# A change to a kernel

A Trainium2 kernel in raw Bass for eight cores. Each change is traced through the code before it is run; then its result is given, and at the end why.

## The inputs

From the reference program:

~~~python
D_MODEL = 1024
BATCH = 2
SEQ = 8192
DEPTH = 4
N_MIXERS = 3
N_META = 16
RMS_EPS = 1e-6
N_HEADS = 16
N_KV_HEADS = 4
HEAD_DIM = 64
GROUP = N_HEADS // N_KV_HEADS
WINDOW = 128
BLOCK = 128
N_BUCKETS = 32
MAX_DISTANCE = 128
CONV_WIDTH = 3
POOL_WINDOWS = (2, 4, 8, 16)
N_POOL_GROUPS = len(POOL_WINDOWS)
POOL_GROUP_DIM = D_MODEL // N_POOL_GROUPS
D_FF = ((8 * D_MODEL + 3 * 256 - 1) // (3 * 256)) * 256
N_ATTN = len(range(0, DEPTH, N_MIXERS))
N_CONV = len(range(1, DEPTH, N_MIXERS))
N_POOL = len(range(2, DEPTH, N_MIXERS))
kernel_name = "hybrid_swa_sink_shortconv_pool_decoder"
def setup_inputs(seed: int = 0) -> dict:
    key = jax.random.key(seed)
    ks = jax.random.split(key, 20)
    f32 = jnp.float32
    qkv_out = (N_HEADS + 2 * N_KV_HEADS) * HEAD_DIM
    nrm = lambda k, shape, s: jax.random.normal(k, shape, f32) * s
    return {
        "x": nrm(ks[0], (BATCH, SEQ, D_MODEL), 1.0),
        "meta_tokens": nrm(ks[1], (N_META, D_MODEL), 1.0),
        "rel_bias_table": nrm(ks[2], (N_BUCKETS, N_HEADS), 0.5),
        "norm_mix": 1.0 + nrm(ks[3], (DEPTH, D_MODEL), 0.02),
        "norm_ffn": 1.0 + nrm(ks[4], (DEPTH, D_MODEL), 0.02),
        "norm_final": 1.0 + nrm(ks[5], (D_MODEL,), 0.02),
        "attn_w_qkv": nrm(ks[6], (N_ATTN, D_MODEL, qkv_out), D_MODEL ** -0.5),
        "attn_b_qkv": nrm(ks[7], (N_ATTN, qkv_out), 0.02),
        "attn_w_o": nrm(ks[8], (N_ATTN, N_HEADS * HEAD_DIM, D_MODEL), (N_HEADS * HEAD_DIM) ** -0.5),
        "attn_b_o": nrm(ks[9], (N_ATTN, D_MODEL), 0.02),
        "attn_sinks": nrm(ks[10], (N_ATTN, N_HEADS), 1.0),
        "conv_w_in": nrm(ks[11], (N_CONV, D_MODEL, 3 * D_MODEL), D_MODEL ** -0.5),
        "conv_w": nrm(ks[12], (N_CONV, CONV_WIDTH, D_MODEL), CONV_WIDTH ** -0.5),
        "conv_w_out": nrm(ks[13], (N_CONV, D_MODEL, D_MODEL), D_MODEL ** -0.5),
        "pool_w": nrm(ks[14], (N_POOL, N_POOL_GROUPS, POOL_GROUP_DIM, POOL_GROUP_DIM), POOL_GROUP_DIM ** -0.5),
        "pool_scale": 1.0 + nrm(ks[15], (N_POOL, D_MODEL), 0.1),
        "ffn_w_gate": nrm(ks[16], (DEPTH, D_MODEL, D_FF), D_MODEL ** -0.5),
        "ffn_w_up": nrm(ks[17], (DEPTH, D_MODEL, D_FF), D_MODEL ** -0.5),
        "ffn_w_down": nrm(ks[18], (DEPTH, D_FF, D_MODEL), D_FF ** -0.5),
    }
~~~

## The kernel

This version passes the check below. Parts that the changes do not touch are left out, as marked.

~~~python
import os
import numpy as np
import concourse.bass as bass
import concourse.mybir as mybir
from concourse.bass_utils import run_bass_kernel_spmd
F32 = mybir.dt.float32
BF16 = mybir.dt.bfloat16
AF = mybir.ActivationFunctionType
ALU = mybir.AluOpType
D = 1024
KC = 8
DFF = 2816
FC = 22
NMETA = 16
# ... lines 15 to 21 left out
RING_ELEMS = 2048
NSLOT = 6
class _Rec:
    def __getattr__(self, name):
        def f(*a, **kw):
            return (name, a, kw)
        return f
_I = _Rec()
# ... lines 30 to 34 left out
class Prog:
# ... lines 36 to 46 left out
    def op(self, eng, fn, reads=(), writes=(), inc=True, dma=None):
# ... lines 48 to 63 left out
        for d in (raw, war):
            for k, v in d.items():
                if k == eng and (eng == "pe" or dma is not None):
                    continue
                if seen.get(k, 0) < v:
                    seen[k] = v
                    waits.append((k, v))
# ... lines 71 to 86 left out
        self.q[eng].append((waits, fn, incinfo))
        return tok
    def alias(self, old_bufs, new_bufs):
        toks = []
        for o in old_bufs:
            if o.lw is not None:
                toks.append(o.lw)
            toks.extend(o.rd)
        for n in new_bufs:
            n.rd.extend(toks)
    def emit(self, nc, final_waits):
        sems = {}
        for k in list(self.cnt.keys()):
            sems[k] = nc.alloc_semaphore("s_" + str(k).replace(" ", "").replace("'", "").replace("(", "").replace(")", "").replace(",", "_"))
        qmap = {"pe": "tensor", "act": "scalar", "dve": "vector", "pool": "gpsimd", "sp": "sync"}
        with nc.Block() as block:
            for eng in self.ENGS:
                lst = self.q[eng]
                fw = final_waits if eng == "sp" else ()
# ... lines 106 to 133 left out
LEFT = 144
XT = LEFT + 144 + CHUNK
NLAYER = 4
NPASS = 3
PASS = (
    dict(c0=0, n=800, tiles=((0, 416), (416, 384)), b0=-3, hb=(-2, 10)),
    dict(c0=800, n=640, tiles=((0, 320), (320, 320)), b0=4, hb=(10, 20)),
    dict(c0=1440, n=768, tiles=((0, 384), (384, 384)), b0=9, hb=(20, 32)),
)
NT = 800
LAST_TILES0 = ((160, 320), (480, 320))
NVS = 8
# ... lines 146 to 148 left out
def _keys(c0, c1, g=32):
    return range(c0 // g, (c1 - 1) // g + 1)
def _hbcol(p, j):
# ... lines 152 to 159 stand in the diff
    for cost, step in main:
        step()
        done += cost
        while i < n and (i + 1) * total <= done * n * 1.0001:
            side[i]()
            i += 1
    while i < n:
        side[i]()
        i += 1
def build():
    nc = bass.Bass("TRN2", target_bir_lowering=False)
    P = Prog()
    B = P.buf
    def din(name, shape):
        return nc.dram_tensor(name, list(shape), F32, kind="ExternalInput").ap()
    x_d = din("x", [128, KC, XT])
# ... lines 176 to 187 left out
    eb_d = din("bias_band", [128, 2 * 4 * 512])
    ebf_d = din("bias_first", [128, 4 * 256])
# ... lines 190 to 197 left out
    def sb(name, shape, dt=F32):
        return nc.alloc_sbuf_tensor("sb_" + name, list(shape), dt)
    h = sb("h", [128, KC, HCOLS])
    abm_raw = sb("abm", [128, KC * NT], BF16)
    abm = abm_raw[:].rearrange("p (k t) -> p k t", k=KC)
    abf = sb("abf", [128, KC, NT], BF16)
    qt_raw = sb("qt", [128, KC * NT], BF16)
    qt = qt_raw[:].rearrange("p (k t) -> p k t", k=KC)
    gbf_raw = sb("gbf", [128, 8 * NT], BF16)
    gbf = gbf_raw[:].rearrange("p (k t) -> p k t", k=8)
    abl = gbf_raw[:, 0:KC * 160].rearrange("p (k t) -> p k t", k=KC)
# ... lines 209 to 213 left out
    ring = sb("ring", [128, NSLOT, RING_ELEMS], BF16)
# ... lines 215 to 219 left out
    eb = sb("eb", [128, 2 * 4 * 512])
    ebm = sb("ebm", [64, 256])
# ... lines 222 to 233 left out
    ebf = scr[:, 0:1024]
    xl = scr[:, 1024:1024 + KC * LEFT].rearrange("p (k t) -> p k t", k=KC)
# ... lines 236 to 239 left out
    NPT = 4
# ... lines 241 to 244 left out
    yf = [r[:, 0:KC * 384 * 2].bitcast(F32).rearrange("p (k w) -> p k w", k=KC) for r in (abm_raw, qt_raw)]
    ps = [nc.alloc_psum_tensor("ps%d" % i, [128, 512], F32) for i in range(8)]
    psb = [B("ps", i) for i in range(8)]
    def gcol(kind, l):
        i = {"mix": l, "ffn": 4 + l, "fin": 8}[kind]
        return gam[:, i * KC:(i + 1) * KC]
    def hk(k, c0, c1):
        return [B("h", k, i) for i in _keys(c0, c1)]
    def tk(name, k, c0, c1):
        return [B(name, k, i) for i in _keys(c0, c1)]
    def tall(name, c0=0, c1=NT):
        return [B(name, k, i) for k in range(KC) for i in _keys(c0, c1)]
# ... lines 257 to 263 left out
    def nxt(name, pool=(0, 1)):
        i = rot.get(name, 0)
        rot[name] = i + 1
        return pool[i % len(pool)]
    def sload(dst, src, sem, *keys):
        bs = [B(*k) for k in keys]
        P.op("sp", _I.dma_start(out=dst, in_=src), writes=bs, dma=sem)
        return bs
    claim("scr", [B("ebf"), B("xl")])
    sload(gam[:], gam_d, "s0", ("gam",))
# ... lines 274 to 285 stand in the diff
    for r in (SINK_ROW, 64 + SINK_ROW):
# ... lines 287 to 301 stand in the diff
    P.op("dve", _I.memset(kt[:], 0.0), writes=[b for pr in range(2) for b in ktk(pr, 0, KTC)])
    P.op("dve", _I.memset(va[:, 0, :], 0.0), writes=[B("va", 0)])
    P.op("dve", _I.memset(vbe[:], 0.0), writes=[B("vbe", s) for s in range(NVS)])
    P.op("dve", _I.memset(vbo[:], 0.0), writes=[B("vbo", s) for s in range(NVS)])
    P.op("dve", _I.memset(zcar[:], 0.0), writes=[B("zcar", c) for c in range(KC)])
    P.op("dve", _I.memset(acar[:], 0.0), writes=[B("acar", c) for c in range(KC)])
# ... lines 308 to 315 stand in the diff
        st = {}
        def square(k):
# ... lines 318 to 345 left out
        steps = [lambda k=k: square(k) for k in range(KC + 1)] + [root]
        if dst is not None:
            steps += [lambda k=k: scale(k) for k in range(KC)]
        return steps, st
    def h_tile(p, t):
# ... lines 351 to 367 stand in the diff
        steps = []
        for t in out_tiles(l, p):
            src, keys = h_tile(p, t)
            steps += norm_steps(src, keys, t[1], gcol("ffn", l), lambda k, t=t: abf[:, k, t[0]:t[0] + t[1]],
                                lambda k, t=t: tk("abf", k, t[0], t[0] + t[1]))[0]
        return steps
    def h_add(p, t, m, bank, scalar_ap=None, mult=False, rd=()):
        c0 = PASS[p]["c0"] + t[0]
        n = t[1]
        dst = h[:, m, c0:c0 + n]
        keys = hk(m, c0, c0 + n)
        if scalar_ap is None:
            P.op("dve", _I.tensor_tensor(out=dst, in0=ps[bank][:, 0:n], in1=dst, op=ALU.add),
                 reads=[psb[bank]] + keys, writes=keys)
        else:
            P.op("dve", _I.scalar_tensor_tensor(out=dst, in0=ps[bank][:, 0:n], scalar=scalar_ap, in1=dst,
                                                op0=(ALU.mult if mult else ALU.add), op1=ALU.add),
                 reads=[psb[bank]] + keys + list(rd), writes=keys)
    MAIN6 = (0, 1, 2, 3, 4, 5)
# ... lines 387 to 392 stand in the diff
                                 rhs=src[:, k, t[0]:t[0] + t[1]], start=(k == 0), stop=(k == nk - 1)),
                 reads=[B("ring", s)] + tk(sname, k, t[0], t[0] + t[1]), writes=[psb[bank]], inc=(k == nk - 1))
    FGRP = ((0, 8), (8, 7), (15, 7))
    def ffn_gu(l, p, g):
        steps = []
        j0, nj = FGRP[g]
        slot = {}
        def step(jj, ti, t):
            if ti == 0:
# ... lines 402 to 408 stand in the diff
            P.op("act", _I.activation(out=sgt[:, si, 0:n], in_=ps[bg][:, 0:n], func=AF.Silu),
                 reads=[psb[bg]], writes=[B("sgt", si)])
            P.op("dve", _I.tensor_tensor(out=gbf[:, jj, t[0]:t[0] + n], in0=ps[bu][:, 0:n], in1=sgt[:, si, 0:n], op=ALU.mult),
                 reads=[psb[bu], B("sgt", si)], writes=tk("gbf", jj, t[0], t[0] + n))
        for jj in range(nj):
# ... lines 414 to 420 stand in the diff
        tiles = out_tiles(l, p)
# ... lines 422 to 428 stand in the diff
        if tile_major:
            order.sort(key=lambda x: x[1])
        for m, ti in order:
            t = tiles[ti]
            steps.append((nj * t[1], lambda m=m, ti=ti, t=t: step(m, ti, t)))
        return steps
    def proj_out(l, p, kind, j):
        steps = []
        tiles = out_tiles(l, p)
        if kind == 2:
            slot = {}
            def pstep(m, t):
# ... lines 441 to 447 stand in the diff
                                         rhs=qt[:, m // 2 * 2 + cc, t[0]:t[0] + t[1]], start=(cc == 0), stop=(cc == 1)),
                         reads=[B("ring", s)] + tk("qt", m // 2 * 2 + cc, t[0], t[0] + t[1]), writes=[psb[bank]], inc=(cc == 1))
                h_add(p, t, m, bank, scalar_ap=psc[:, m:m + 1], mult=True, rd=[B("psc")])
            for t in tiles:
                for m in range(KC):
                    steps.append((2 * t[1], lambda m=m, t=t: pstep(m, t)))
            return steps
        w_d = ao_d[j] if kind == 0 else co_d
        slot = {}
# ... lines 457 to 463 stand in the diff
            else:
                h_add(p, t, m, bank)
        for t in tiles:
            for m in range(KC):
                steps.append((KC * t[1], lambda m=m, t=t: step(m, t)))
        return steps
    def bcast_last(ap, n):
        return bass.AP(ap.tensor, ap.offset, [list(d) for d in ap.ap] + [[0, n]])
    def kcol(p, pos):
        b = pos // 128
        return 192 * (b - PASS[p]["b0"]) + 64 + pos - 128 * b
    def vslot(p, b):
        return b - PASS[p]["b0"]
# ... lines 477 to 487 stand in the diff
                    sr = bcast_last(srow.rearrange("p (v g) -> p v g", v=4), 64)
                    dst = eb[r:r + 1, par * 2048:(par + 1) * 2048].rearrange("p (v c x) -> p v c x", v=4, c=2)[:, :, 1, :]
                    P.op("act", _I.activation(out=dst.rearrange("p v (g q) -> p v g q", g=4), in_=sr, func=AF.Exp),
                         reads=[B("sinkst", r), B("eb")], writes=[B("eb")])
                    P.op("act", _I.activation(out=ebf[r:r + 1, :].rearrange("p (v g q) -> p v g q", v=4, g=4), in_=sr, func=AF.Exp),
                         reads=[B("sinkst", r), B("ebf")], writes=[B("ebf")])
                if l == 0:
                    r = SINK_ROW
# ... lines 496 to 502 stand in the diff
                P.op("dve", _I.tensor_copy(out=kt[:, :, 64:192], in_=kt[:, :, c:c + 128]),
                     reads=[b for pr in range(2) for b in ktk(pr, c, c + 128)],
                     writes=[b for pr in range(2) for b in ktk(pr, 64, 192)])
                P.op("dve", _I.tensor_copy(out=va[:, 0, :], in_=va[:, nb - 1, :]),
                     reads=[B("va", nb - 1)], writes=[B("va", 0)])
        steps.append((0, prelude))
        slot = {}
# ... lines 510 to 516 stand in the diff
                 reads=[psb[bank], B("attb")], writes=tk("qt", c, t[0], t[0] + t[1]))
# ... lines 518 to 524 stand in the diff
                    P.op("pe", _I.matmul(ps[bank][:, 0:LEFT], lhsT=ring[:, slot["k"], off:off + 128], rhs=abl[:, k, 0:LEFT],
                                         start=(k == 0), stop=(k == KC - 1)),
                         reads=[B("ring", slot["k"]), B("abl")], writes=[psb[bank]], inc=(k == KC - 1))
                a, n, pos = 0, LEFT, -LEFT - 144
            else:
                group(bank, t[1], slot["k"], pr * KC * 128, abm, "abm", t)
                a, n, pos = 0, t[1], PASS[p]["c0"] + t[0] - (NMETA + 144)
                if p == 0 and t[0] == 0:
                    src = ps[bank][:, 0:NMETA]
                    src = bass.AP(src.tensor, src.offset, [list(src.ap[0]), [0, NVS + 1], [1, NMETA]])
# ... lines 535 to 539 left out
            while a < n:
                c = kcol(p, pos)
                if pos % 128 == 0 and n - a >= 128:
# ... lines 543 to 545 left out
                    src = ps[bank][:, a:a + nb * 128].rearrange("p (b t) -> p b t", b=nb)
                    keys = [x for i in range(nb) for x in ktk(pr, c + 192 * i, c + 192 * i + 128)]
                    w = nb * 128
                else:
                    w = min(n - a, 128 - pos % 128)
                    dst, src, keys = kt[:, pr, c:c + w], ps[bank][:, a:a + w], ktk(pr, c, c + w)
                P.op("act", _I.activation(out=dst, in_=src, func=AF.Identity, bias=attb[:, j, 8 + pr:9 + pr], scale=1.0),
                     reads=[psb[bank], B("attb")], writes=keys)
                a, pos = a + w, pos + w
        def vmm(lhs, lkeys, r0, rows):
# ... lines 556 to 562 stand in the diff
                     reads=[B("ring", s)] + lkeys(k), writes=[psb[bank]], inc=(k == KC - 1))
            return bank
        def vmeta():
            bank = vmm(lambda k: abm[:, k, 0:NMETA], lambda k: tk("abm", k, 0, NMETA), 0, NMETA)
            P.op("dve", _I.tensor_tensor(out=vm[:], in0=ps[bank][0:NMETA, 0:256], in1=attbv[0:NMETA, j, :], op=ALU.add),
                 reads=[psb[bank], B("attbv")], writes=[B("vm")])
            src = bass.AP(vm[:].tensor, vm[:].offset, [list(vm[:].ap[0]), [0, NVS], [1, 256]])
            P.op("dve", _I.tensor_copy(out=vbe[0:NMETA, :, :], in_=src), reads=[B("vm")], writes=[B("vbe", s) for s in range(NVS)])
            P.op("dve", _I.tensor_copy(out=vbo[64:64 + NMETA, :, :], in_=src), reads=[B("vm")], writes=[B("vbo", s) for s in range(NVS)])
        def vstep(b):
            r0, rows = 0, 128
            if l == 0 and p == 0 and b < -1:
                if b == -3:
                    r0, rows, c = 96, 32, 0
                else:
                    c = 32
                bank = vmm(lambda k: abl[:, k, c:c + rows], lambda k: [B("abl")], r0, rows)
            else:
                c = 160 + 128 * b if p == 0 else 128 * (b - PASS[p]["b0"] - 1)
                bank = vmm(lambda k: abm[:, k, c:c + 128], lambda k: tk("abm", k, c, c + 128), 0, 128)
            s = vslot(p, b)
            P.op("dve", _I.tensor_tensor(out=va[r0:r0 + rows, s, :], in0=ps[bank][r0:r0 + rows, 0:256],
                                         in1=attbv[r0:r0 + rows, j, :], op=ALU.add),
                 reads=[psb[bank], B("attbv")], writes=[B("va", s)])
        def vspread(s0, s1):
            if s1 <= s0:
                return
            P.op("dve", _I.tensor_copy(out=vbo[0:64, s0:s1, :], in_=va[64:128, s0:s1, :]),
# ... lines 591 to 607 stand in the diff
            steps.append((2048, lambda b=b: vstep(b)))
# ... lines 609 to 615 stand in the diff
            items += [(-3, pr, 16, 16) for pr in range(2)]
        j0, j1 = PASS[p]["hb"]
        if p == 0 and l > 0:
# ... lines 619 to 624 stand in the diff
            jb, pr, qc, nq = it
            st = {"it": it}
            W = 4 * nq
            sb_ = [nxt("S", SBANKS), nxt("S", SBANKS)]
# ... lines 629 to 635 stand in the diff
                cols = (kcol(p, 64 * (jb - 1)), kcol(p, 64 * (jb - 2)))
            for ch in range(2):
                for hf in range(2):
                    w = ktap(hf, pr, cols[ch])
                    rk = ktk(pr, cols[ch], cols[ch] + 128)
                    P.op("pe", _I.matmul(ps[sb_[hf]][:, ch * 256:ch * 256 + W].rearrange("p (g q) -> p g q", g=4), lhsT=w,
                                         rhs=qt[hf * 64:(hf + 1) * 64, 4 * pr:4 * pr + 4, qc:qc + nq], start=True, stop=True),
                         reads=rk + [x for c in range(4) for x in tk("qt", 4 * pr + c, qc, qc + nq)],
                         writes=[psb[sb_[hf]]], inc=(ch == 1))
            for hf in range(2):
                kv = 2 * pr + hf
# ... lines 647 to 652 stand in the diff
                e0 = (par * 4 + kv) * 512
                def mul(r0, r1, c0, c1, tab, tkey, scalar=None):
                    if scalar is None:
                        P.op("dve", _I.tensor_tensor(out=Pt[r0:r1, pb[hf], c0:c1], in0=ps[bank][r0:r1, c0:c1], in1=tab, op=ALU.mult),
                             reads=[psb[bank], B(tkey)], writes=[B("Pt", pb[hf])])
                    else:
                        P.op("dve", _I.scalar_tensor_tensor(out=Pt[r0:r1, pb[hf], c0:c1], in0=ps[bank][r0:r1, c0:c1],
                                                            scalar=flags[r0:r1, 1:2], in1=tab, op0=ALU.mult, op1=ALU.mult),
                             reads=[psb[bank], B(tkey), B("flags")], writes=[B("Pt", pb[hf])])
# ... lines 662 to 674 left out
                else:
                    src = ps[bank][:, 0:512].rearrange("p (c w) -> p c w", c=2)
                    dst = Pt[:, pb[hf], :].rearrange("p (c w) -> p c w", c=2)
                    tab = eb[:, e0:e0 + 512].rearrange("p (c g q) -> p c g q", c=2, g=4)
                    for ch in range(2):
                        P.op("dve", _I.tensor_tensor(out=dst[:, ch, 0:W].rearrange("p (g q) -> p g q", g=4),
                                                     in0=src[:, ch, 0:W].rearrange("p (g q) -> p g q", g=4),
                                                     in1=tab[:, ch, :, o:64], op=ALU.mult),
                             reads=[psb[bank], B("eb")], writes=[B("Pt", pb[hf])])
            if par == 0:
                st["va"] = vslot(p, jb // 2 - 1)
                st["vb"] = (vbe, "vbe", vslot(p, jb // 2))
# ... lines 687 to 693 stand in the diff
            ob = nxt("O", OBANKS)
            st["ob"] = ob
# ... lines 696 to 718 left out
        def back(st):
            jb, pr, qc, nq = st["it"]
            W = 4 * nq
            ob, ri = st["ob"], st["ri"]
            if jb == "m":
                W, chunks = 128, range(8)
            else:
                chunks = range(4 * pr, 4 * pr + 4)
            P.op("dve", _I.tensor_tensor(out=qt[:, chunks[0]:chunks[-1] + 1, qc:qc + nq],
                                         in0=ps[ob][:, 0:W].rearrange("p (g q) -> p g q", q=nq),
                                         in1=rden[:, ri, 0:W].rearrange("p (g q) -> p g q", q=nq), op=ALU.mult),
                 reads=[psb[ob], B("rden", ri)], writes=[x for c in chunks for x in tk("qt", c, qc, qc + nq)])
        def front_m(it):
            st = {"it": it}
            sb_ = [nxt("S", SBANKS), nxt("S", SBANKS)]
            pb = [nxt("pt", range(NPT)) for _ in range(2)]
            st["pb"] = pb
            for pr in range(2):
                for hf in range(2):
                    P.op("pe", _I.matmul(ps[sb_[hf]][0:64, pr * 64:(pr + 1) * 64].rearrange("p (g q) -> p g q", g=4),
                                         lhsT=kt[hf * 64:(hf + 1) * 64, pr, 0:64],
                                         rhs=qt[hf * 64:(hf + 1) * 64, 4 * pr:4 * pr + 4, 0:NMETA], start=True, stop=True),
                         reads=ktk(pr, 0, 64) + [x for c in range(4) for x in tk("qt", 4 * pr + c, 0, NMETA)],
                         writes=[psb[sb_[hf]]], inc=(pr == 1))
# ... lines 743 to 754 stand in the diff
            for what in range(2):
                for pr in range(2):
                    for hf in range(2):
                        kv = 2 * pr + hf
                        w = vbe[0:64, 0, kv * 64:(kv + 1) * 64] if what == 0 else ones64[0:64, :]
                        P.op("pe", _I.matmul(ps[ob][hf * 64:(hf + 1) * 64, what * 256 + pr * 64:what * 256 + (pr + 1) * 64], lhsT=w,
                                             rhs=Pt[0:64, st["pb"][hf], pr * 64:(pr + 1) * 64], start=True, stop=True),
                             reads=[B("vbe", 0), B("ones64"), B("Pt", st["pb"][hf])], writes=[psb[ob]],
                             inc=(what == 1 and pr == 1 and hf == 1))
# ... lines 764 to 777 stand in the diff
        def prelude():
            if p == 0:
                claim("scr", [B("zt", i) for i in range(2)] + [B("cacc", i) for i in range(2)])
        def step(c, ti, t):
            n = t[1]
            banks = []
            for part in range(3):
# ... lines 785 to 791 stand in the diff
            zi = nxt("zt")
            si = nxt("sgt")
            P.op("act", _I.copy(out=sgt[:, si, 0:n], in_=ps[bU][:, 0:n]), reads=[psb[bU]], writes=[B("sgt", si)])
            P.op("dve", _I.tensor_copy(out=zt[:, zi, 0:2], in_=zcar[:, c, :]), reads=[B("zcar", c)], writes=[B("zt", zi)])
            P.op("dve", _I.tensor_tensor(out=zt[:, zi, 2:2 + n], in0=ps[bC][:, 0:n], in1=sgt[:, si, 0:n], op=ALU.mult),
                 reads=[psb[bC], B("sgt", si)], writes=[B("zt", zi)])
            P.op("dve", _I.tensor_copy(out=zcar[:, c, :], in_=zt[:, zi, n:n + 2]), reads=[B("zt", zi)], writes=[B("zcar", c)])
            P.op("dve", _I.tensor_scalar_mul(out=cacc[:, zi, 0:n], in0=zt[:, zi, 0:n], scalar1=cw[:, c:c + 1]),
                 reads=[B("zt", zi), B("cw")], writes=[B("cacc", zi)])
            for tap in (1, 2):
                P.op("dve", _I.scalar_tensor_tensor(out=cacc[:, zi, 0:n], in0=zt[:, zi, tap:tap + n],
                                                    scalar=cw[:, tap * KC + c:tap * KC + c + 1], in1=cacc[:, zi, 0:n],
                                                    op0=ALU.mult, op1=ALU.add),
                     reads=[B("zt", zi), B("cw"), B("cacc", zi)], writes=[B("cacc", zi)])
            P.op("dve", _I.tensor_tensor(out=qt[:, c, t[0]:t[0] + n], in0=ps[bB][:, 0:n], in1=cacc[:, zi, 0:n], op=ALU.mult),
                 reads=[psb[bB], B("cacc", zi)], writes=tk("qt", c, t[0], t[0] + n))
        steps.append((0, prelude))
        for c in range(KC):
            for ti, t in enumerate(PASS[p]["tiles"]):
# ... lines 811 to 817 stand in the diff
        def one(k, t, src, keys, st):
            n = t[1]
            W = NMETA + n
            ri = st["ri"]
            ki = nxt("afk")
            P.op("dve", _I.tensor_copy(out=afk[:, ki, 0:NMETA], in_=acar[:, k, :]), reads=[B("acar", k)], writes=[B("afk", ki)])
            P.op("dve", _I.scalar_tensor_tensor(out=afk[:, ki, NMETA:W], in0=src(k), scalar=gcol("mix", l)[:, k:k + 1],
                                                in1=rstd[:, ri, 0:n], op0=ALU.mult, op1=ALU.mult),
                 reads=keys(k) + [B("rstd", ri), B("gam")], writes=[B("afk", ki)])
# ... lines 827 to 842 left out
            okeys = tk("qt", k, t[0], t[0] + n)
            P.op("dve", _I.scalar_tensor_tensor(out=qt[:, k, t[0]:t[0] + n], in0=pls[:, last, NMETA:W], scalar=1.0 / w,
                                                in1=afk[:, ki, NMETA:W], op0=ALU.mult, op1=ALU.subtract),
                 reads=[B("pls", last), B("afk", ki)], writes=okeys)
            if p == 0 and t[0] == 0:
                M2 = 2 * NMETA
                P.op("dve", _I.tensor_tensor(out=pls[:, last, NMETA:M2], in0=pls[:, last, NMETA:M2],
                                             in1=pic[:, k * NMETA:(k + 1) * NMETA], op=ALU.mult),
# ... lines 851 to 863 stand in the diff
        P.op("dve", _I.tensor_scalar_mul(out=tmpb[:], in0=h[:, :, 0:NMETA], scalar1=flags[:, 0:1]),
             reads=[x for k in range(KC) for x in hk(k, 0, NMETA)] + [B("flags")], writes=[B("tmpb")])
        P.op("dve", _I.scalar_tensor_tensor(out=h[:, :, c:c + NMETA], in0=h[:, :, c:c + NMETA], scalar=flags[:, 1:2],
                                            in1=tmpb[:], op0=ALU.mult, op1=ALU.add),
# ... lines 868 to 890 stand in the diff
    def mixer_prep(i):
        if i >= N:
# ... lines 893 to 937 stand in the diff
    return 4 * (2 * (c // 4)) + c % 4, 4 * (2 * (c // 4) + 1) + c % 4
def _pairs(a):
    n = a.shape[0]
    return np.ascontiguousarray(a.reshape(n // 2, 2, 128, -1).transpose(0, 2, 1, 3)).reshape(n // 2, 128, -1)
def _prep_shared(inp):
# ... lines 943 to 949 left out
    gu = np.empty((4, FC, 128, 2, KC, 128), np.float32)
    dn = np.zeros((4, 3, 4, 128, 2 * 8 * 128), np.float32)
# ... lines 952 to 955 left out
        for g, (j0, nj) in enumerate(((0, 8), (8, 7), (15, 7))):
# ... lines 957 to 992 left out
    eb = np.empty((128, 2, 2, 16, 64), np.float32)
# ... lines 994 to 999 left out
    eb = eb.reshape(128, 2, 2, 4, 4, 64).transpose(0, 1, 3, 2, 4, 5)
# ... lines 1001 to 1061 left out
~~~

## The check

Each version is built for the chip and then run in the instruction-level simulator with its race detector on. The run must end, and the outputs must be finite and agree with the reference within bounds. A version can fail by a data race, a semaphore race, a deadlock, NaN or inf, wrong values, a read of memory that it has not written, or a refusal by the build. The simulator fills memory that was never written with NaN and refuses most reads of bytes that still belong to an earlier tile.

## Change 1, to the kernel above

~~~diff
--- before.py
+++ after.py
@@ -152,8 +152,8 @@
     if p == 0:
         return 32 + 64 * (j + 2)
     return 64 * (j - PASS[p]["hb"][0])
-def _run(main, side=()):
-    total = float(sum(c for c, _ in main)) or 1.0
+def _run(main, side=(), share=1.0):
+    total = (float(sum(c for c, _ in main)) or 1.0) * share
     done = 0.0
     i = 0
     n = len(side)
@@ -274,12 +274,10 @@
     hall = lambda c0, c1: [("h", k, i) for k in range(KC) for i in _keys(c0, c1)]
     x_of = lambda c0, c1: x_d[:, :, LEFT + c0 - NMETA:LEFT + c1 - NMETA]
     sload(h[:, :, 0:NMETA], meta_d, "x0", ("h0m",))
-    sload(h[:, 0:4, NMETA:416], x_of(NMETA, 416)[:, 0:4, :], "x0", ("h0a",))
-    sload(h[:, 4:8, NMETA:416], x_of(NMETA, 416)[:, 4:8, :], "x0", ("h0b",))
+    for a in range(0, KC, 2):
+        sload(h[:, a:a + 2, NMETA:416], x_of(NMETA, 416)[:, a:a + 2, :], "x0", ("h0", a))
     for key in hall(0, 416):
         B(*key).lw = ("x0", P.cnt["x0"])
-    sload(xl, x_d[:, :, 0:LEFT], "x1", ("xl",))
-    sload(h[:, :, 416:800], x_of(416, 800), "x2", *hall(416, 800))
     small = []
     small += sload(attb[:], ab_d.rearrange("l p c -> p l c"), "s1", ("attb",))
     small += sload(attbv[:], abv_d.rearrange("l p c -> p l c"), "s1", ("attbv",))
@@ -287,15 +285,19 @@
         small += sload(sinkst[r:r + 1, :], sink_d.rearrange("l c -> (l c)").unsqueeze(0), "s1", ("sinkst", r))
     small += sload(flags[:], flag_d, "s1", ("flags",))
     small += sload(ebm[:], ebm_d, "s1", ("ebm",))
-    small += sload(ebf, ebf_d, "s1", ("ebf",))
-    small += sload(eb[:], eb_d, "s1", ("eb",))
     small += sload(cw[:], cw_d, "s1", ("cw",))
     small += sload(psc[:], psc_d, "s1", ("psc",))
     small += sload(pic[:], pic_d, "s1", ("pic",))
     for b in small:
         b.lw = ("s1", P.cnt["s1"])
-    sload(h[:, :, 800:1440], x_of(800, 1440), "x3", *hall(800, 1440))
-    sload(h[:, :, 1440:2208], x_of(1440, 2208), "x4", *hall(1440, 2208))
+    sload(xl, x_d[:, :, 0:LEFT], "x1", ("xl",))
+    sload(h[:, :, 416:800], x_of(416, 800), "x2", *hall(416, 800))
+    sload(ebf, ebf_d, "s2", ("ebf",))
+    sload(eb[:], eb_d, "s3", ("eb",))
+    def load_rest(i):
+        c0, c1 = ((800, 1440), (1440, 2208))[i]
+        P.op("sp", _I.dma_start(out=h[:, :, c0:c1], in_=x_of(c0, c1)), reads=tk("qt", 7, 0, 32),
+             writes=[B(*key) for key in hall(c0, c1)], dma="x%d" % (3 + i))
     P.op("dve", _I.memset(onesb[:], 1.0 / 1024.0), writes=[B("onesb")])
     P.op("dve", _I.memset(ones64[:], 1.0), writes=[B("ones64")])
     P.op("dve", _I.memset(epsb[:], EPS), writes=[B("epsb")])
@@ -308,8 +310,9 @@
     unit_ctr = [0]
     def load_unit(src_ap, nelem):
         s = unit_ctr[0] % NSLOT
+        after = [B("h", 0, 0)] if unit_ctr[0] == 2 else []
         unit_ctr[0] += 1
-        P.op("pool", _I.dma_start(out=ring[:, s, 0:nelem], in_=src_ap), writes=[B("ring", s)], dma=("ring", s))
+        P.op("pool", _I.dma_start(out=ring[:, s, 0:nelem], in_=src_ap), reads=after, writes=[B("ring", s)], dma=("ring", s))
         return s
     ctr = {"sq": 0, "nrm": 0}
     def norm_steps(hsrc, hkeys, n, g, dst, dkeys):
@@ -351,17 +354,18 @@
         c0 = PASS[p]["c0"] + t[0]
         return (lambda k: h[:, k, c0:c0 + t[1]]), (lambda k: hk(k, c0, c0 + t[1]))
     def norm_mix(l, p):
-        steps = []
+        parts = []
         for t in PASS[p]["tiles"]:
             src, keys = h_tile(p, t)
-            steps += norm_steps(src, keys, t[1], gcol("mix", l), lambda k, t=t: abm[:, k, t[0]:t[0] + t[1]],
-                                lambda k, t=t: tk("abm", k, t[0], t[0] + t[1]))[0]
+            parts.append(norm_steps(src, keys, t[1], gcol("mix", l), lambda k, t=t: abm[:, k, t[0]:t[0] + t[1]],
+                                lambda k, t=t: tk("abm", k, t[0], t[0] + t[1]))[0])
         if l == 0 and p == 0:
-            steps += norm_steps(lambda k: xl[:, k, :], lambda k: [B("xl")], LEFT, gcol("mix", 0),
+            left = norm_steps(lambda k: xl[:, k, :], lambda k: [B("xl")], LEFT, gcol("mix", 0),
                                 lambda k: abl[:, k, 0:LEFT], lambda k: [B("abl")])[0]
-            steps.append(lambda: P.op("dve", _I.tensor_copy(out=abl[:, :, LEFT:160], in_=abm[:, :, 16:32]),
+            left.append(lambda: P.op("dve", _I.tensor_copy(out=abl[:, :, LEFT:160], in_=abm[:, :, 16:32]),
                                       reads=tall("abm", 16, 32), writes=[B("abl")]))
-        return steps
+            parts.append(left)
+        return parts
     def out_tiles(l, p):
         return LAST_TILES0 if (l == NLAYER - 1 and p == 0) else PASS[p]["tiles"]
     def norm_ffn(l, p):
@@ -387,6 +391,7 @@
     MAIN3 = (0, 1, 2)
     SBANKS = (3, 4, 5)
     OBANKS = (6, 7)
+    main_banks = [MAIN6]
     def group(bank, n, s, off, src, sname, t, nk=KC, rows=128):
         for k in range(nk):
             P.op("pe", _I.matmul(ps[bank][:, 0:n], lhsT=ring[:, s, off + k * 128:off + k * 128 + 128],
@@ -402,7 +407,7 @@
                 slot[jj] = load_unit(gu_d[l, j0 + jj], 2 * KC * 128)
             s = slot[jj]
             n = t[1]
-            bg, bu = nxt("main", MAIN6), nxt("main", MAIN6)
+            bg, bu = nxt("main", main_banks[0]), nxt("main", main_banks[0])
             group(bg, n, s, 0, abf, "abf", t)
             group(bu, n, s, KC * 128, abf, "abf", t)
             si = nxt("sgt")
@@ -414,7 +419,7 @@
             for ti, t in enumerate(out_tiles(l, p)):
                 steps.append((16 * t[1], lambda jj=jj, ti=ti, t=t: step(jj, ti, t)))
         return steps
-    def ffn_dn(l, p, g, banks, tile_major=False):
+    def ffn_dn(l, p, g, tile_major=False):
         steps = []
         nj = FGRP[g][1]
         slot = {}
@@ -422,7 +427,7 @@
         def step(m, ti, t):
             if m // 2 not in slot:
                 slot[m // 2] = load_unit(dn_d[l, g, m // 2][:, 0:2 * nj * 128], 2 * nj * 128)
-            bank = nxt("main", banks)
+            bank = nxt("main", main_banks[0])
             group(bank, t[1], slot[m // 2], (m % 2) * nj * 128, gbf, "gbf", t, nk=nj)
             h_add(p, t, m, bank)
         order = [(m, ti) for m in range(KC) for ti in range(len(tiles))]
@@ -441,7 +446,7 @@
                 if "s" not in slot:
                     slot["s"] = load_unit(pw_d, 4 * 2 * 256)
                 s = slot["s"]
-                bank = nxt("main", MAIN6)
+                bank = nxt("main", main_banks[0])
                 for cc in range(2):
                     off = (m // 2 * 2 + cc) * 256 + (m % 2) * 128
                     P.op("pe", _I.matmul(ps[bank][:, 0:t[1]], lhsT=ring[:, s, off:off + 128],
@@ -457,7 +462,7 @@
         def step(m, t):
             if m // 2 not in slot:
                 slot[m // 2] = load_unit(w_d[m // 2], 2 * KC * 128)
-            bank = nxt("main", MAIN6)
+            bank = nxt("main", main_banks[0])
             group(bank, t[1], slot[m // 2], (m % 2) * KC * 128, qt, "qt", t)
             if kind == 0:
                 h_add(p, t, m, bank, scalar_ap=attb[:, j, 10 + m:11 + m], rd=[B("attb")])
@@ -477,11 +482,14 @@
     def attn_in(l, j, p):
         steps = []
         tiles = PASS[p]["tiles"]
-        def prelude():
+        def tables():
             if p == 0:
                 if l > 0:
                     claim("scr", [B("ebf")])
                     P.op("sp", _I.dma_start(out=ebf, in_=ebf_d), writes=[B("ebf")], dma=("ebf", l))
+                else:
+                    P.op("act", _I.activation(out=eb[:], in_=eb[:], func=AF.Exp), reads=[B("eb")], writes=[B("eb")])
+                    P.op("act", _I.activation(out=ebm[:], in_=ebm[:], func=AF.Exp), reads=[B("ebm")], writes=[B("ebm")])
                 P.op("act", _I.activation(out=ebf, in_=ebf, func=AF.Exp), reads=[B("ebf")], writes=[B("ebf")])
                 for par, r in ((0, SINK_ROW), (1, 64 + SINK_ROW)):
                     srow = sinkst[r:r + 1, j * 16:(j + 1) * 16]
@@ -496,7 +504,8 @@
                     srow = sinkst[r:r + 1, j * 16:(j + 1) * 16]
                     P.op("act", _I.activation(out=ebm[r:r + 1, :].rearrange("p (a q) -> p a q", a=16), in_=bcast_last(srow, NMETA), func=AF.Exp),
                          reads=[B("sinkst", r), B("ebm")], writes=[B("ebm")])
-            else:
+        def prelude():
+            if p > 0:
                 pp = PASS[p - 1]
                 nb = PASS[p]["b0"] + 1 - pp["b0"]
                 c = 64 + (nb - 1) * 192
@@ -510,7 +519,7 @@
         def qstep(c, t):
             if c // 2 not in slot:
                 slot[c // 2] = load_unit(aq_d[j, c // 2], 2 * KC * 128)
-            bank = nxt("main", MAIN6)
+            bank = nxt("main", main_banks[0])
             group(bank, t[1], slot[c // 2], (c % 2) * KC * 128, abm, "abm", t)
             P.op("act", _I.activation(out=qt[:, c, t[0]:t[0] + t[1]], in_=ps[bank][:, 0:t[1]], func=AF.Identity,
                                       bias=attb[:, j, c:c + 1], scale=1.0),
@@ -518,7 +527,7 @@
         def kstep(pr, t, left=False):
             if "k" not in slot:
                 slot["k"] = load_unit(ak_d[j], 2 * KC * 128)
-            bank = nxt("main", MAIN6)
+            bank = nxt("main", main_banks[0])
             if left:
                 for k in range(KC):
                     off = pr * KC * 128 + k * 128
@@ -556,7 +565,7 @@
             if "v" not in slot:
                 slot["v"] = load_unit(av_d[j], KC * 256)
             s = slot["v"]
-            bank = nxt("main", MAIN6)
+            bank = nxt("main", main_banks[0])
             for k in range(KC):
                 P.op("pe", _I.matmul(ps[bank][r0:r0 + rows, 0:256], lhsT=lhs(k), rhs=ring[:, s, k * 256:(k + 1) * 256],
                                      start=(k == 0), stop=(k == KC - 1)),
@@ -591,17 +600,33 @@
                  reads=[B("va", s) for s in range(s0, s1)], writes=[B("vbo", s) for s in range(s0, s1)])
             P.op("dve", _I.tensor_copy(out=vbe[64:128, s0:s1, :], in_=va[0:64, s0:s1, :]),
                  reads=[B("va", s) for s in range(s0, s1)], writes=[B("vbe", s) for s in range(s0, s1)])
+        if l == 0 and p == 0:
+            parts = []
+            for ti, t in enumerate(tiles):
+                part = [(8 * t[1], lambda c=c, t=t: qstep(c, t)) for c in range(KC)]
+                for pr in range(2):
+                    part.append((8 * t[1], lambda pr=pr, t=t: kstep(pr, t)))
+                    if ti == 0:
+                        part.append((8 * LEFT, lambda pr=pr: kstep(pr, None, True)))
+                if ti == 0:
+                    part.append((2048, vmeta))
+                blocks = range(-3, 2) if ti == 0 else range(2, 5)
+                part += [(2048, lambda b=b: vstep(b)) for b in blocks]
+                part.append((0, lambda a=vslot(p, blocks[0]), b=vslot(p, blocks[-1]) + 1: vspread(a, b)))
+                if ti == 0:
+                    part.append((0, tables))
+                parts.append(part)
+            return parts
+        steps.append((0, tables))
         for c in range(KC):
             for t in out_tiles(l, p):
                 steps.append((8 * t[1], lambda c=c, t=t: qstep(c, t)))
         for pr in range(2):
-            if l == 0 and p == 0:
-                steps.append((8 * LEFT, lambda pr=pr: kstep(pr, None, True)))
             for t in tiles:
                 steps.append((8 * t[1], lambda pr=pr, t=t: kstep(pr, t)))
         if p == 0:
             steps.append((2048, vmeta))
-            blocks = range(-3 if l == 0 else -1, 5)
+            blocks = range(-1, 5)
         else:
             blocks = range(PASS[p]["b0"] + 1, PASS[p]["hb"][1] // 2)
         for b in blocks:
@@ -609,7 +634,7 @@
         s0 = vslot(p, blocks[0]) if p == 0 else 0
         steps.append((0, lambda: vspread(s0, vslot(p, blocks[-1]) + 1)))
         return steps
-    def attn_core(l, p):
+    def attn_items(l, p):
         items = []
         if p == 0 and l == 0:
             items.append(("m", 0, 0, NMETA))
@@ -619,6 +644,8 @@
             j0 = 0
         for jb in range(j0, j1):
             items += [(jb, pr, _hbcol(p, jb), 64) for pr in range(2)]
+        return items
+    def attn_core(l, p, items):
         def ktap(hf, pr, c):
             return kt[hf * 64:(hf + 1) * 64, pr, c:c + 128]
         def front(it):
@@ -629,7 +656,6 @@
             pb = [nxt("pt", range(NPT)) for _ in range(2)]
             st["pb"] = pb
             par = jb % 2
-            o = 64 - nq
             if par == 0:
                 cols = (kcol(p, 64 * (jb - 2)), kcol(p, 64 * jb) - 64)
             else:
@@ -647,6 +673,14 @@
                 bank = sb_[hf]
                 S = ps[bank][:, 0:512] if nq == 64 else ps[bank][:, 0:512].rearrange("p (c w) -> p c w", c=2)[:, :, 0:W]
                 P.op("act", _I.activation(out=S, in_=S, func=AF.Exp, scale=0.125), reads=[psb[bank]], writes=[psb[bank]])
+            st["sb"] = sb_
+            return st
+        def weigh(st):
+            jb, pr, qc, nq = st["it"]
+            W = 4 * nq
+            sb_, pb = st["sb"], st["pb"]
+            par = jb % 2
+            o = 64 - nq
             for hf in range(2):
                 kv = 2 * pr + hf
                 bank = sb_[hf]
@@ -687,7 +721,6 @@
             else:
                 st["va"] = vslot(p, jb // 2)
                 st["vb"] = (vbo, "vbo", vslot(p, jb // 2 - 1))
-            return st
         def mid(st):
             jb, pr, qc, nq = st["it"]
             W = 4 * nq
@@ -743,12 +776,17 @@
             for hf in range(2):
                 S = ps[sb_[hf]][0:64, 0:128]
                 P.op("act", _I.activation(out=S, in_=S, func=AF.Exp, scale=0.125), reads=[psb[sb_[hf]]], writes=[psb[sb_[hf]]])
+            st["sb"] = sb_
+            return st
+        def weigh_m(st):
+            sb_, pb = st["sb"], st["pb"]
+            for hf in range(2):
+                S = ps[sb_[hf]][0:64, 0:128]
                 for pr in range(2):
                     kv = 2 * pr + hf
                     P.op("dve", _I.tensor_tensor(out=Pt[0:64, pb[hf], pr * 64:(pr + 1) * 64], in0=S[:, pr * 64:(pr + 1) * 64],
                                                  in1=ebm[:, kv * 64:(kv + 1) * 64], op=ALU.mult),
                          reads=[psb[sb_[hf]], B("ebm")], writes=[B("Pt", pb[hf])])
-            return st
         def mid_m(st):
             ob = nxt("O", OBANKS)
             st["ob"] = ob
@@ -764,14 +802,17 @@
             invert(st, 128, 256)
         states = {}
         n = len(items)
-        def step(i):
+        def first(i):
             if i < n:
                 states[i] = (front_m if items[i][0] == "m" else front)(items[i])
+            if 0 <= i - 2 < n:
+                back(states[i - 2])
+        def second(i):
+            if i < n:
+                (weigh_m if items[i][0] == "m" else weigh)(states[i])
             if 0 <= i - 1 < n:
                 (mid_m if items[i - 1][0] == "m" else mid)(states[i - 1])
-            if 0 <= i - 2 < n:
-                back(states[i - 2])
-        return [lambda i=i: step(i) for i in range(n + 2)]
+        return [lambda i=i, f=f: f(i) for i in range(n + 2) for f in (first, second)]
     def conv_in(l, p):
         steps = []
         slot = {}
@@ -785,7 +826,7 @@
                 i = 3 * c + part
                 if i // 2 not in slot:
                     slot[i // 2] = load_unit(ci_d[i // 2], 2 * KC * 128)
-                bank = nxt("main", MAIN6)
+                bank = nxt("main", main_banks[0])
                 banks.append(bank)
                 group(bank, n, slot[i // 2], (i % 2) * KC * 128, abm, "abm", t)
             bB, bC, bU = banks
@@ -811,7 +852,7 @@
                 steps.append((24 * t[1], lambda c=c, ti=ti, t=t: step(c, ti, t)))
         return steps
     def pool_mix(l, p):
-        steps = []
+        parts = []
         def prelude():
             if p == 0:
                 claim("scr", [B("afk", i) for i in range(2)] + [B("pls", i) for i in range(3)])
@@ -851,13 +892,12 @@
                      reads=[B("pls", last), B("pic")], writes=[B("pls", last)])
                 P.op("dve", _I.tensor_tensor(out=qt[:, k, 0:NMETA], in0=pls[:, last, NMETA:M2], in1=afk[:, ki, NMETA:M2], op=ALU.subtract),
                      reads=[B("pls", last), B("afk", ki)], writes=okeys)
-        steps.append(prelude)
         for t in PASS[p]["tiles"]:
             src, keys = h_tile(p, t)
             stats, st = norm_steps(src, keys, t[1], None, None, None)
-            steps += stats
-            steps += [lambda k=k, t=t, src=src, keys=keys, st=st: one(k, t, src, keys, st) for k in range(KC)]
-        return steps
+            parts.append(stats + [lambda k=k, t=t, src=src, keys=keys, st=st: one(k, t, src, keys, st) for k in range(KC)])
+        parts[0].insert(0, prelude)
+        return parts
     def blend():
         c = NMETA + 128
         keys = [x for k in range(KC) for x in hk(k, c, c + NMETA)]
@@ -868,23 +908,22 @@
              reads=[B("tmpb"), B("flags")] + keys, writes=keys)
     out_sems = []
     def final(p, regions):
-        steps = []
+        parts = []
         for t, r in zip(out_tiles(NLAYER - 1, p), regions):
             src, keys = h_tile(p, t)
             key = B("yf", r)
             def begin(r=r, key=key):
                 name = ("abm", "qt")[r]
                 P.alias(tall(name), [key])
-            steps.append(begin)
-            steps += norm_steps(src, keys, t[1], gcol("fin", 0), lambda k, r=r, t=t: yf[r][:, k, 0:t[1]], lambda k, key=key: [key])[0]
+            steps = [begin] + norm_steps(src, keys, t[1], gcol("fin", 0), lambda k, r=r, t=t: yf[r][:, k, 0:t[1]], lambda k, key=key: [key])[0]
             def store(r=r, t=t, key=key):
                 o = PASS[p]["c0"] + t[0] - (NMETA + 144)
                 sem = ("outq", len(out_sems))
                 out_sems.append(sem)
                 P.op("sp", _I.dma_start(out=out_d[:, :, o:o + t[1]], in_=yf[r][:, :, 0:t[1]]), reads=[key], dma=sem)
                 P.alias([key], tall(("abm", "qt")[r]))
-            steps.append(store)
-        return steps
+            parts.append(steps + [store])
+        return parts
     N = NLAYER * NPASS
     def lp(i):
         return i // NPASS, i % NPASS
@@ -893,45 +932,84 @@
             return []
         l, p = lp(i)
         kind = l % 3
-        steps = [blend] if (p == 0 and kind in (1, 2)) else []
-        return steps + (pool_mix(l, p) if kind == 2 else norm_mix(l, p))
+        parts = pool_mix(l, p) if kind == 2 else norm_mix(l, p)
+        if p == 0 and kind in (1, 2):
+            parts[0].insert(0, blend)
+        return parts
     def mixer_in(i):
+        if i >= N:
+            return []
         l, p = lp(i)
         kind = l % 3
         if kind == 0:
             return attn_in(l, l // 3, p)
         return conv_in(l, p) if kind == 1 else []
-    def mixer_core(i):
-        l, p = lp(i)
-        return attn_core(l, p) if l % 3 == 0 else []
+    def has_core(i):
+        return i < N and lp(i)[0] % 3 == 0
     def mixer_out(i):
         l, p = lp(i)
         return proj_out(l, p, l % 3, l // 3)
-    for step in mixer_prep(0):
+    def split(steps, cuts):
+        total = float(sum(cuts))
+        out, a, acc = [], 0, 0.0
+        for c in cuts:
+            acc += c
+            b = int(round(len(steps) * acc / total))
+            out.append(steps[a:b])
+            a = b
+        return out
+    def beside(main, core, more=()):
+        if core:
+            main_banks[0] = MAIN3
+        _run(main, core + list(more))
+        main_banks[0] = MAIN6
+    def ffn(i):
+        l, p = lp(i)
+        prep = mixer_prep(i + 2)
+        if l == NLAYER - 1 and p > 0:
+            prep = final(p - 1, ((0, 0), (0, 1))[p - 1])
+        prep = prep + [[]] * (2 - len(prep))
+        items = attn_items(*lp(i + 1)) if has_core(i + 1) else []
+        early = i + 1 < N and not mixer_in(i + 2)
+        nf = norm_ffn(*lp(i + 1)) if early else []
+        gu = [ffn_gu(l, p, g) for g in range(3)]
+        dn = [ffn_dn(l, p, g, tile_major=(i == N - 1 and g == 2)) for g in range(3)]
+        if items:
+            parts = split(items, (8, 7) if early else (8, 7, 7)) + [[]]
+            for g in range(3):
+                _run(gu[g], prep[g] if g < 2 else ())
+                beside(dn[g], attn_core(*lp(i + 1), parts[g]) if parts[g] else [], nf if g == 2 else ())
+                if early and g == 1:
+                    _run(mixer_out(i + 1))
+        else:
+            _run(gu[0])
+            if i + 1 < N:
+                _run(mixer_out(i + 1))
+            _run(dn[0] + gu[1], prep[0])
+            _run(dn[1] + gu[2], prep[1])
+            _run(dn[2], nf)
+        return bool(items) and not early, early
+    for step in sum(mixer_prep(0), []):
         step()
-    P.op("act", _I.activation(out=eb[:], in_=eb[:], func=AF.Exp), reads=[B("eb")], writes=[B("eb")])
-    P.op("act", _I.activation(out=ebm[:], in_=ebm[:], func=AF.Exp), reads=[B("ebm")], writes=[B("ebm")])
+    first, second = mixer_in(0)
+    _run(first)
+    load_rest(0)
+    load_rest(1)
+    items = attn_items(0, 0)
+    beside(second, attn_core(0, 0, items[0:15]))
+    P.alias([B("abl")], tall("gbf"))
+    out0 = mixer_out(0)
+    beside(out0[0:KC], attn_core(0, 0, items[15:]))
+    _run(out0[KC:], sum(mixer_prep(1), []))
+    _run(mixer_in(1), norm_ffn(0, 0), 0.9)
     for i in range(N):
-        l, p = lp(i)
-        _run(mixer_in(i))
-        for step in mixer_core(i):
-            step()
-        _run(mixer_out(i))
-        for step in norm_ffn(l, p):
-            step()
-        if i == 0:
-            P.alias([B("abl")], tall("gbf"))
-        side = mixer_prep(i + 1) if i + 1 < N else []
-        if l == NLAYER - 1 and p > 0:
-            side = final(p - 1, (0, 0)) + side if p == 1 else side
-        for g in range(3):
-            gu = ffn_gu(l, p, g)
-            dn = ffn_dn(l, p, g, MAIN6, tile_major=(i == N - 1 and g == 2))
-            _run(gu)
-            _run(dn, side if g == 2 else ())
-        if i == N - 1:
-            for step in final(1, (0, 0)) + final(2, (0, 1)):
-                step()
+        out, early = ffn(i)
+        if out:
+            _run(mixer_out(i + 1))
+        if i + 1 < N and not early:
+            _run(mixer_in(i + 2), norm_ffn(*lp(i + 1)), 0.9)
+    for step in sum(final(2, (0, 1)), []):
+        step()
     P.emit(nc, final_waits=tuple(out_sems))
     return nc
 def _heads(c):
~~~

### Trace

**Step 1. The hunks in order.**
- `_run`: gains `share`, which scales `total`.
- Loads: x0 becomes the meta load plus four pairs of `h` chunks. xl, x2, ebf (`s2`) and eb (`s3`) come later; x3 and x4 move into `load_rest`, which reads `qt` chunk 7.
- `load_unit`: the third unit also reads B("h",0,0).
- `norm_mix`, `pool_mix`, `final`: return lists of parts.
- `main_banks[0]` replaces MAIN6 and `banks`, read at call time.
- `attn_in`: `tables` split from `prelude`; l=0, p=0 returns two parts by tile.
- `attn_core`: takes items; front is split into front and weigh; each trip becomes `first` and `second`.
- Driver: `split`, `beside`, `ffn(i)`; the mixer runs one or two units ahead.

**Step 2. Ordering model.** `P.op` derives waits from reads and writes in emission order. It skips same-engine waits only for PE and for DMA issuers. PE matmuls complete in program order by the Trainium skill's tensor engine page. So the main danger is a wrong emission order, a missing key, or a rotating slot reused while held.

**Step 3. Do the new load semaphores admit an early wait?** x0 carries five DMAs, and `B(*key).lw = ("x0", P.cnt["x0"])` sets the full total for keys 0..12. The s1 buffers get the final count the same way. s2 and s3 carry one DMA each. The DMA page's warning about a shared semaphore concerns intermediate counts; only totals are waited on here. Closed.

**Step 4. load_rest.** Columns 800..1440 are keys 25..44 and 1440..2208 are keys 45..68. x2 ends at 799, key 24, so nothing overlaps. It is called after `_run(first)`, when `qstep(7, tile 0)` has been emitted, so SP waits on that ACT token. eb and ebf stand earlier on the SP queue, so `tables` on ACT can finish; no cycle forms. The first reader is mixer_prep(1), emitted later. A later `back` that writes qt chunk 7 waits for x3 and x4, which depend only on finished work. The extra wait of unit 2 on x0 has no cycle either.

**Step 5. Ring slots across the split.** `slot` is shared by both parts. The first part loads q units 0..3, k as 4 and v as 5: six units with NSLOT = 6. The second part finds all of them in `slot`, and the core loads none, so no slot is replaced before `out0` loads unit 6. `out0[0:KC]` loads units 6..9; `out0[KC:]` uses them with no load between. The count fits exactly.

**Step 6. Does core items[0:15] need tile 1 data?** Items are one "m", two of -3, and 24 for jb = -2..9: 27 in all. The first 15 end at jb = 3, whose column is 32+64*5 = 352, up to 416, exactly tile 0. Its K columns are kcol(128) = 832 and kcol(64) = 704, positions below 256. Tile 0 covers positions up to 416-160 = 256. jb = 2 reads 768..896, also inside. V slots are at most vslot(1) = 4, and the first part spreads slots 0..4. `vstep(1)` reads abm 288..416. The second part spreads 5..7 and vstep(4) ends at 800. Block -2 reads abl 32..160, filled by LEFT plus the copy from abm 16..32, emitted in the third norm part. jb = -3 reads slots 1 and 0; slot 0 was memset to zero. `second` writes qt, kt and va outside what this core uses.

**Step 7. Tables.** For l=0, exp of eb and ebm precedes the sink rows, and `tables` ends part one, before any core. For l=3 it runs once in mixer_in(9), after core(2) and after prep(8), the last user of afk and pls in scr. The conv use of scr (mixer_in 3..5) ends before prep(6) in ffn(4).

**Step 8. PSUM between front and weigh.** Main steps now run between the two. With a core present, `beside` sets MAIN3 = 0,1,2, against S banks 3..5 and O banks 6,7. front(i+1) follows weigh(i), so the third S bank suffices. Each `attn_core` call drains through n+2 trips before MAIN6 returns, since `_run` empties the side list. Pt has four slots: item i holds two while mid(i-1) reads the other two. `st["va"]` is set in weigh(i) and read in mid(i), one trip later. back(i-2) now precedes mid(i-1), which only frees the O bank earlier. `weigh` defines o, W, par, sb_, pb; the omitted lines of its multiply branches are not visible.

**Step 9. The norm banks.** The body of `norm_steps` is left out. Norms never run together with a core: when `nf` is passed to `beside`, the third part is empty, so MAIN6 stands as when norms ran beside dn before. Held `rstd` indices are not interleaved either, as each side list holds one norm stream.

**Step 10. Driver, first trips.** Before the loop: core(0), out(0), prep(1), mixer_in(1) with norm_ffn(0).
- i=0: ffn(0) emits prep(2) into abm, after mixer_in(1) read it, and core(1). Then come out(1), and mixer_in(2) with norm_ffn(1). The kt prelude copy follows core(1).
- i=1: prep(3) with blend reads pass 0 after ffn(0); core(2); out(2); mixer_in(3) overwrites qt after out(2).

The abl alias precedes the first gbf write, and all abl readers lie in part one.

**Step 11. Middle trips: does pool_mix overwrite qt too early?** ffn(4) has mixer_in(6) = [], so early is true. It emits gu[0], then mixer_out(5), and only then prep(6), which writes qt. norm_ffn(5) sits beside dn[2], after every gu has read abf. ffn(5) and ffn(6) repeat this. ffn(7) is not early: out(8), prep(9) to abm, then mixer_in(9). acar and zcar keep pass order. prep(i+2) reads the pass finished by ffn(i-1), since (i+2)%3 = (i-1)%3.

**Step 12. Last trips.** i=10: prep is final(0,(0,0)) in abm, free after mixer_in(11). core(11) in two parts, then out(11) after g = 1, and norm_ffn(11) in g = 2. `mixer_in(12)` returns [] by the new guard. i=11: final(1,(0,1)) may use qt, since out(11) is done. Then final(2,(0,1)) reuses both regions; `yf` keys make the writes wait for the store DMAs. Tiles of 320 and 384 fit the width 384. All six stores are emitted once.

**Step 13. Forecast.** No fault was found. The riskiest access is the reuse of six ring units over both parts, closed by `NSLOT = 6` with no load in between; next is the S bank held across main steps, closed by `main_banks[0] = MAIN3`. Unprinted lines in weigh and norm_steps leave a remainder of doubt. The version should pass.

Verdict before the run: it passes the check (chance of passing: 88 in 100).

### Result

The version passed the check. It also gave the right result on a Trainium2 chip.

## Why change 1 passed

A near version produced NaN or inf:

~~~text
NonfiniteError: dt.float32@ps6_set+256:[[512, 128], [1, 256]]_acted has 4416 nan elements, 13.4765625%
~~~

From that version to this one (the hunks that bear on the fault; one other is left out):

~~~diff
--- before.py
+++ after.py
@@ -635,18 +635,16 @@
         steps.append((0, lambda: vspread(s0, vslot(p, blocks[-1]) + 1)))
         return steps
-    def attn_core(l, p, part=None):
+    def attn_items(l, p):
         items = []
+        if p == 0 and l == 0:
+            items.append(("m", 0, 0, NMETA))
+            items += [(-3, pr, 16, 16) for pr in range(2)]
         j0, j1 = PASS[p]["hb"]
-        if p == 0 and l == 0:
-            if part == 0:
-                items.append(("m", 0, 0, NMETA))
-                items += [(-3, pr, 16, 16) for pr in range(2)]
-                j1 = 4
-            else:
-                j0 = 4
-        elif p == 0:
+        if p == 0 and l > 0:
             j0 = 0
         for jb in range(j0, j1):
             items += [(jb, pr, _hbcol(p, jb), 64) for pr in range(2)]
+        return items
+    def attn_core(l, p, items):
         def ktap(hf, pr, c):
             return kt[hf * 64:(hf + 1) * 64, pr, c:c + 128]
@@ -970,22 +968,26 @@
         prep = mixer_prep(i + 2)
         if l == NLAYER - 1 and p > 0:
-            prep = final(p - 1, ((0, 0), (0, 1))[p - 1]) + prep
-        core = attn_core(*lp(i + 1)) if has_core(i + 1) else []
+            prep = final(p - 1, ((0, 0), (0, 1))[p - 1])
+        prep = prep + [[]] * (2 - len(prep))
+        items = attn_items(*lp(i + 1)) if has_core(i + 1) else []
         early = i + 1 < N and not mixer_in(i + 2)
         nf = norm_ffn(*lp(i + 1)) if early else []
-        preps = prep + [[]] * (3 - len(prep))
-        if early and core:
-            cores = split(core, (8, 7)) + [[]]
+        gu = [ffn_gu(l, p, g) for g in range(3)]
+        dn = [ffn_dn(l, p, g, tile_major=(i == N - 1 and g == 2)) for g in range(3)]
+        if items:
+            parts = split(items, (8, 7) if early else (8, 7, 7)) + [[]]
+            for g in range(3):
+                _run(gu[g], prep[g] if g < 2 else ())
+                beside(dn[g], attn_core(*lp(i + 1), parts[g]) if parts[g] else [], nf if g == 2 else ())
+                if early and g == 1:
+                    _run(mixer_out(i + 1))
         else:
-            cores = split(core, (8, 7, 7))
-        for g in range(3):
-            _run(ffn_gu(l, p, g), preps[g])
-            if g == 0 and i + 1 < N and not core:
+            _run(gu[0])
+            if i + 1 < N:
                 _run(mixer_out(i + 1))
-            down = ffn_dn(l, p, g, tile_major=(i == N - 1 and g == 2))
-            beside(down, cores[g], nf if g == 2 else ())
-            if g == 1 and early and core:
-                _run(mixer_out(i + 1))
-        return core and not early, early
+            _run(dn[0] + gu[1], prep[0])
+            _run(dn[1] + gu[2], prep[1])
+            _run(dn[2], nf)
+        return bool(items) and not early, early
     for step in sum(mixer_prep(0), []):
         step()
~~~

The easiest place to break is a score pair held between `front` and `weigh`, while a cut between down-projection and gate/up work returns `main_banks[0]` to `MAIN6`. `parts = split(items, (8, 7) if early else (8, 7, 7)) + [[]]` cuts whole items, and every `attn_core(*lp(i + 1), parts[g])` drains through `range(n + 2)` before `main_banks[0] = MAIN6`.

The near version cut the list of half-steps. Unit 1 has 20 items, 44 half-steps, cuts at 16 and 30: both even, so no score pair is held there. One O bank still waits for `back`, but it lies outside `MAIN6`; whether the norms beside `ffn_gu` touch it is not printed. Unit 2 has 24 items, 52 half-steps, cuts at 19 and 35. After 19, `first(9)` has put scores in two of banks 3, 4, 5 and `second(9)` has not read them. `ffn_gu` with `MAIN6` then overwrites them. These accesses stay ordered through `psb`, so no race shows; `weigh` multiplies signed gate or up values, and denominators can turn negative.

If only the cores draw from the O rotation (`norm_steps` is left out), item 9 takes the O bank of call 27 + 20 + 9 = 56, counted from 0, even, so `ps6`. Columns 256 onward hold the `ones64` sums in `mid_m`, and presumably in `mid`, whose lines are left out: the message's bank and offset. Item 17 would also be `ps6`; item 9 comes first. That the NaN is an activation of a negative sum is likely; `invert` is left out. The rule comes from the code.

The trace in hindsight. The forecast was right. Step 8 decided it: "Each `attn_core` call drains through n+2 trips before MAIN6 returns", with MAIN3 kept off banks 3..5. The recounted numbers hold: six ring units, 27 first items, keys 25..44 and 45..68, five x0 DMAs, columns 832 and 704. Step 13 put the ring units ahead of the held S banks; the near version's failure fits the latter. Steps 8 and 9 leaned on left-out lines of `weigh` and `norm_steps`; the pass settles those doubts for the simulator, and the reported chip run gave the right result.

To carry over. When a software-pipelined step list is cut into parts and other work between the parts may use a wider PSUM bank set, compute each cut index and check that no bank is still held there, or that each part drains first.
